# A change to a kernel

A Trainium2 kernel in raw Bass. Each change is traced through the code before it is run; then its result is given, and at the end why.

## The inputs

From the reference program:

~~~python
D_MODEL = 1024
BATCH = 1
SEQ = 512
DEPTH = 1
SB_HEADS = 8
SB_HEAD_DIM = 64
SB_WIDTH = SB_HEADS * SB_HEAD_DIM
Q_BLOCK = 128
CONV_WIDTH = D_MODEL // 2
CONV_K = 3
MEM_LEN = 256
MEM_HEADS = 4
MEM_HEAD_DIM = D_MODEL // MEM_HEADS
FFN_HIDDEN = -(-8 * D_MODEL // (3 * 256)) * 256
EPS = 1e-6
IN_SPLITS = (SB_WIDTH, SB_WIDTH, SB_WIDTH, CONV_WIDTH, CONV_WIDTH, CONV_WIDTH, D_MODEL, D_MODEL)
IN_WIDTH = sum(IN_SPLITS)
GRID_W = 64
CTX_LEN = 256
N_MIXERS = 2
N_MOD = 6
NORM_EPS = 1e-6
NA_HEADS = 16
NA_HEAD_DIM = D_MODEL // NA_HEADS
NA_WIN_H = 8
NA_WIN_W = 16
HY_FILTER_WIDTH = 64
HY_EMB_DIM = 33
HY_BANDS = (HY_EMB_DIM - 1) // 2
HY_SHORT_WIDTH = 3
HY_DECAY_TARGET = 1e-2
HY_SHORT_DECAY_PCT = 0.3
HY_LONG_DECAY_PCT = 1.5
D_FF = 2816
FFN_CONV_WIDTH = 3
_drawn_inputs = setup_inputs
def setup_inputs(seed=0):
    out = dict(first_inputs(seed))
    for name, value in second_inputs(seed + 1).items():
        if name != "x":
            out[name + "_2"] = value
    return out
def setup_inputs(seed=0):
    import zlib
    import numpy as np
    out = dict(_drawn_inputs(seed))
    spreads = {}
    factors = {'norm_mem_q': 8.0,
     'norm_mem_kv': 7.546,
     'l0_norm1_2': 8.0,
     'l0_na_q_gain_2': 8.0,
     'l0_na_k_gain_2': 8.0,
     'l0_na_rpb_2': 8.0,
     'l0_ffn_conv_b_2': 29.532,
     'l0_norm2_2': 7.713}
    for name, (base, spread) in spreads.items():
        noise = np.random.default_rng([zlib.crc32(name.encode()), seed]).standard_normal(out[name].shape)
        drawn = base * np.exp(spread * noise) if base else spread * noise
        out[name] = __import__('jax').numpy.asarray(drawn.astype(out[name].dtype))
    for name, factor in factors.items():
        out[name] = (out[name] * factor).astype(out[name].dtype)
    return out
~~~

## The kernel

This version passes the check below. Parts that the changes do not touch are left out, as marked.

~~~python
from contextlib import ExitStack
import numpy as np
import concourse.bass as bass
from concourse import mybir
F32 = mybir.dt.float32
F32R = mybir.dt.float32r
ACT = mybir.ActivationFunctionType
ALU = mybir.AluOpType
AX = mybir.AxisListType
P = 128
SEQ, MEM, CTX, D = 512, 256, 256, 1024
KT = D // P
TT = SEQ // P
SB_HEADS, SB_DIM = 8, 64
MEM_HEADS, MEM_DIM = 4, 256
# ... lines 16 to 19 left out
NA_HEADS, NA_DIM, WIN_W = 16, 64, 16
EPS = 1e-6
NEG = -1.0e30
C_IDENT, C_TRI, C_ONES, C_MASK, C_ONE, C_EPS, C_HEADS, C_WIN = 0, 128, 256, 384, 512, 513, 514, 516
# ... lines 24 to 38 left out
        after = LAYERS[n + 1][2] if n + 1 < len(LAYERS) else 0
# ... lines 40 to 42 left out
def over(eng, n, base, body):
    if n <= 4:
        for i in range(n):
            body(i, (base + i) % 2, i == n - 1)
        return
    m = (n - 1) // 2 * 2
    with eng.Fori(0, m, 2) as i:
        body(i, base % 2, False)
        body(i + 1, (base + 1) % 2, False)
    for i in range(m, n):
        body(i, (base + i) % 2, i == n - 1)
# ... lines 54 to 82 left out
def program(nc, t, consts, out):
    tab = layer_table()
    n_units = sum(x[1] for x in tab.values())
    ctx = ExitStack()
    with ctx:
# ... lines 88 to 90 left out
        xT = place("xT", 0, [P, KT, SEQ])
        raw = [place(f"w_raw{s}", 4096 + 2048 * s, [P, 2048]) for s in range(2)]
        whi = [place(f"w_hi{s}", 8192 + 2048 * s, [P, 2048], F32R) for s in range(2)]
        wlo = [place(f"w_lo{s}", 12288 + 2048 * s, [P, 2048], F32R) for s in range(2)]
        h_hi = place("h_hi", 16384, [P, KT, SEQ], F32R)
        h_lo = place("h_lo", 20480, [P, KT, SEQ], F32R)
# ... lines 97 to 102 left out
        ident = cst[:, C_IDENT:C_IDENT + P]
        one = cst[:, C_ONE:C_ONE + 1]
        eps = cst[:, C_EPS:C_EPS + 1]
        r_ident, r_tri, r_ones, r_mask = (cstr[:, P * n:P * n + P] for n in range(4))
        r_heads = r_tri
        std = small[:, 0:4]
        rstd = small[:, 4:8]
# ... lines 110 to 121 left out
        tb = [place("tb0", G + 9728, [P, 512]), place("tb1", G + 24064, [P, 512])]
        tb3 = [tb[0], place("tb3", G + 11776, [P, 512])]
        sq = place("sq", G + 10240, [P, 2, SEQ])
        sqacc = place("sqacc", G + 11264, [P, SEQ])
# ... lines 126 to 184 left out
        modv = small[:, 72:136]
        gain1, gain2, gain1c = (small[:, x:x + 8] for x in (136, 144, 152))
# ... lines 187 to 191 left out
        q_hi = place("q_hi", G + 20480, [P, KT, SEQ], F32R)
        q_raw = place("q_raw", G + 4096, [P, KT, SEQ])
        q_lo = place("q_lo", G + 4096, [P, KT, SEQ], F32R)
# ... lines 195 to 216 left out
        bias = [place(f"bias{b}", G + 2048 + 1024 * b, [P, 4, 256]) for b in range(2)]
# ... lines 218 to 232 left out
        ps = ctx.enter_context(nc.psum_tensor("ps", [P, 8, 512], F32))
        def bank(n, cols=512):
            return ps[:, n, 0:cols]
        def sem(name):
            return ctx.enter_context(nc.semaphore(name))
        w_dma = [sem(f"w_dma{s}") for s in range(2)]
        w_hi, w_lo, pe_done, evac = sem("w_hi"), sem("w_lo"), sem("pe_done"), sem("evac")
# ... lines 240 to 245 left out
        stat_ps, std_done, rstd_done, r_ps = sem("stat_ps"), sem("std_done"), sem("rstd_done"), sem("r_ps")
        ht, hhi, hlo = sem("ht"), sem("hhi"), sem("hlo")
        x_sq, x_acc, eps_sq_done = sem("x_sq"), sem("x_acc"), sem("eps_sq_done")
# ... lines 249 to 269 left out
        xfin, hc_t, hc_h, hc_l = sem("xfin"), sem("hc_t"), sem("hc_h"), sem("hc_l")
# ... lines 271 to 281 left out
        np_ps, np_h, np_l, no_ps, no_hi, no_lo = (sem(n) for n in ("np_ps", "np_h", "np_l", "no_ps", "no_hi", "no_lo"))
# ... lines 283 to 290 left out
        squares_of = dict(mix=sq_mix, mem_o=sq, down1=sq, na_o=sq)
        sums_of = dict(mix=sqacc_mix, mem_o=sqacc, down1=sqacc, na_o=sqacc)
        def head_job(i):
            if 1 <= i <= 4:
                return dict(n=i - 1, j=i - 1, context=True, raw=k_raw[(i - 1) % 2], sq=ksq, sq_hi=ksq_hi, sq_lo=ksq_lo, rs=krs)
            if 5 <= i <= 8:
                return dict(n=i - 1, j=i - 5, context=False, sq=qsq, sq_hi=qsq_hi, sq_lo=qsq_lo, rs=qrs)
# ... lines 298 to 301 left out
        NA_G = 4 * NA_HEADS
# ... lines 303 to 309 left out
            return kv[:, 2 * j:2 * j + 2, 512 * half:512 * half + 512]
        def context_stacks(j, half):
            return kv[:, 2 * j:2 * j + 2, 1024:1536].rearrange("p a (r c) -> p a r c", c=64)[:, :, :, 32 * half:32 * half + 32]
        def values_of(a):
            return 0 if a == 0 else 1 + (a - 1) % 2
        def spill_values(eng, i, x, taus=range(TT), context=True):
            cols = slice(256 * i, 256 * i + 256)
            src, done = ((vo_hi[i // 3], v_spill_hi[i]), (vo_lo[i // 3], v_spill_lo[i]))[x]
            for tau in taus:
                to = v_scr[x, 256 * tau:256 * tau + 256, cols].rearrange("(q r w) f -> r w q f", q=4, r=2)
                for r in range(2):
# ... lines 321 to 326 stand in the diff
            return x.rearrange("p (t r c) -> p t r c", t=TT, c=16)
        def strips_of_rows(x):
            return x.rearrange("p (r t c) -> p t r c", t=TT, c=16)
        def q_scaled(job):
            return (q_tmp if job["j"] < 3 else q_tmp_last)[:, :, :]
        VECTORS = [(rowsA, V_MIX, "norm_mix", 8), (rowsA, V_MQ, "norm_mem_q", 8), (rowsA, V_MKV, "norm_mem_kv", 8),
                   (rowsA, V_FFN, "norm_ffn", 8), (rowsA, V_FIN, "norm_final", 8), (rowsA, V_N1, "l0_norm1_2", 8),
                   (rowsA, V_N2, "l0_norm2_2", 8), (rowsA, V_CONV, "conv_w", 12), (rowsA, V_C, "c_2", 8),
                   (rowsA, V_CC, "c_ctx_2", 8), (rowsA, V_CB, "l0_ffn_conv_b_2", 22),
                   (rowsB, V_BMOD, "l0_b_mod_2", 48), (rowsB, V_CW, "l0_ffn_conv_w_2", 66)]
        def vector_loads(eng):
# ... lines 338 to 348 left out
        def _(sp):
# ... lines 350 to 352 left out
            def load(u, s, parts):
                if not isinstance(u, int) or u >= 2:
                    sp.wait_ge(w_lo, u - 1)
                for dst, src in parts:
                    sp.dma_start(dst, src).then_inc(w_dma[s], 16)
            def weights(name):
                return t[name].rearrange("l (k p) n -> p (l k) n", p=P)
            def pair_layer(name, w, col0=0, after_first=None):
                b, n, _, _ = tab[name]
                def body(i, s, last):
                    dst = raw[s][:, :].rearrange("p (k n) -> p k n", n=256)
                    load(b + i, s, [(dst[:, 4 * g:4 * g + 4, :], w[:, 4 * g:4 * g + 4, at(i * 256 + col0, 256)])
                                    for g in range(2)])
                    if after_first and i == 0:
                        after_first()
                over(sp, n, b, body)
            def two_layer(name, w, col_a, col_b):
                b, n, _, _ = tab[name]
                def body(i, s, last):
                    dst = raw[s][:, :].rearrange("p (k n) -> p k n", n=256)
                    load(b + i, s, [(dst[:, :, 128 * g:128 * g + 128], w[:, :, at(i * 128 + c, 128)])
                                    for g, c in enumerate((col_a, col_b))])
                over(sp, n, b, body)
# ... lines 376 to 460 left out
            for head in range(1, NA_HEADS - 2):
# ... lines 462 to 466 left out
                if head % 2 == 0:
                    a = head // 2 + 1
                    values_spilled(a // 2)
                    if a >= 3:
                        sp.wait_ge(no_ps, 2 * a - 2)
# ... lines 472 to 489 left out
        def _(act):
            act.dma_start(cst[:, :], consts).then_inc(cst_in, 16)
            def split_w(u, s, size):
                act.wait_ge(w_dma[s], 16 * u + (32 if s == 0 else 16))
                if not isinstance(u, int) or u >= 2:
                    act.wait_ge(pe_done, u - 1)
                act.activation(whi[s][:, 0:size], raw[s][:, 0:size], ACT.Copy).then_inc(w_hi, 1)
            def next_split(name, i, s, last):
                b, _, size, after = tab[name]
                if not last or after:
                    split_w(b + i + 1, 1 - s, after if last else size)
            def norm_std(n):
                act.wait_ge(stat_ps, n + 1)
                act.activation(std, bank(7)[:, 0:4], ACT.Sqrt, bias=eps, scale=1.0 / D).then_inc(std_done, 1)
            def high_parts(n, ks=range(KT)):
                for k in ks:
                    act.wait_ge(ht, KT * n + k + 1)
                    act.activation(h_hi[:, k, :], tb[k % 2][:, :], ACT.Copy).then_inc(hhi, 1)
# ... lines 508 to 529 left out
            for i in range(n):
# ... lines 531 to 533 left out
                for m in range(2):
                    act.activation(qk_hi[:, 2 * i + m, :], bank(2 * s + m), ACT.Copy,
                                   scale=SB_DIM ** -0.5 if i < 2 else 1.0).then_inc(split_hi, 1)
# ... lines 537 to 592 left out
            def mod_multiply(name, i):
# ... lines 594 to 600 left out
                for k in range(KT):
                    last = act.activation(mod_tmp[:, k, :], mod_raw[c % 2][:, k, :], ACT.Copy,
                                          scale=silu_c[:, 8 * vec + k:8 * vec + k + 1])
                last.then_inc(mod_mul, 1)
            def squares(name, per, after=None, walk=over):
                b, n, _, _ = tab[name]
                sq = squares_of[name]
                def body(i, s, last):
                    next_split(name, i, s, last)
                    mod_multiply(name, i)
                    act.wait_ge(evac, b + i + 1)
                    for m in range(per):
                        act.activation(sq[:, at(m if per == 2 else s, 1), :], xT[:, at(i * per + m), :],
                                       ACT.Square).then_inc(x_sq, 1)
                    if after:
                        after(i)
                walk(act, n, b, body)
# ... lines 618 to 640 left out
            def mem_q_high(i):
# ... lines 642 to 645 left out
                for m in range(2):
                    act.activation(qm_hi[i % 2][:, m, :], bank(2 * (u % 2) + m), ACT.Copy,
                                   scale=MEM_DIM ** -0.5).then_inc(split_hi, 1)
# ... lines 649 to 698 left out
            def x_squares(i):
                for m in range(2):
                    act.activation(sq[:, m, :], xT[:, 2 * i + m, :], ACT.Square).then_inc(x_sq, 1)
            def x_gain_high(i):
                for k in (2 * i, 2 * i + 1):
                    act.activation(xg_hi[:, k, :], xT[:, k, :], ACT.Copy, scale=vcol(V_FFN + k)).then_inc(hhi, 1)
# ... lines 705 to 715 left out
            def up(name, count):
                b, n, _, _ = tab[name]
                def body(i, s, last):
# ... lines 719 to 724 left out
                    act.activation(a_hi[:, at(i), :], af[:, at(s), :], ACT.Copy).then_inc(a_hi_done, 1)
# ... lines 726 to 735 left out
            for i in range(n):
# ... lines 737 to 739 left out
                act.activation(sq[:, i % 2, :], xT[:, i, :], ACT.Square).then_inc(x_sq, 1)
                act.activation(sq_fin[:, i % 2, :], xT[:, i, :], ACT.Square, scale=vcol(V_FIN + i)).then_inc(x_sq, 1)
                if i == 5:
                    act.wait_ge(hc_t, KT)
                    act.activation(hc_hi[:, :, :], ctxT[:, :, :], ACT.Copy).then_inc(hc_h, 1)
            next_split("na_qkv", 0, tab["na_qkv"][0] % 2, False)
            act.wait_ge(eps_sq_done, 1)
            act.wait_ge(stat_ps, 3)
            act.activation(std, bank(7)[:, 0:4], ACT.Sqrt, bias=eps_sq, scale=1.0 / D).then_inc(std_done, 1)
            act.wait_ge(stat_ps, 4)
            act.activation(std0[:, 0:4], bank(2 * ((tab["na_qkv"][0] + 1) % 2))[:, 0:4], ACT.Sqrt, bias=eps, scale=1.0 / D).then_inc(std_done, 1)
            def high_parts_shifted(n, shift, tb):
                for k in range(KT):
                    act.wait_ge(ht, KT * (n - 1) + k + 1)
                    act.activation(h_hi[:, k, :], tb[k % 2][:, :], ACT.Identity,
                                   bias=modv[:, shift + k:shift + k + 1]).then_inc(hhi, 1)
# ... lines 756 to 763 left out
            def na_out(head):
                a, half = divmod(head, 2)
                act.wait_ge(no_ps, head + 1)
                rows = slice(64 * half, 64 * half + 64)
                act.activation(q_hi[rows, a, :].rearrange("p (r t c) -> p t r c", t=4, c=16),
                               bank(6 + half)[0:64, :].rearrange("p (t r c) -> p t r c", t=4, r=8), ACT.Copy).then_inc(no_hi, 1)
            def head_squares(i, job):
                act.wait_ge(evac, tab["na_qkv"][0] + i)
                x = slice(2 * job["j"], 2 * job["j"] + 2)
                if job["context"]:
                    act.activation(job["sq"][:, :].rearrange("p (a n) -> p a n", a=2), job["raw"][:, :, :], ACT.Square).then_inc(hn_sq, 1)
                else:
                    act.activation(job["sq"][:, :].rearrange("p (a n) -> p a n", a=2), q_raw[:, x, :], ACT.Square).then_inc(hn_sq, 1)
            def head_squares_high(job):
# ... lines 778 to 780 left out
                act.activation(job["sq_hi"][:, :], job["sq"][:, :], ACT.Copy).then_inc(hn_sh, 1)
# ... lines 782 to 794 left out
            def head_factors(i, job):
                act.wait_ge(hn_ps, job["n"] + 1)
                if job["context"]:
                    act.activation(job["rs"][:, 0:1024].rearrange("p (a n) -> p a n", a=2), ps[:, 6:8, :],
                                   ACT.Ln, bias=eps, scale=1.0 / NA_DIM)
                    last = act.activation(job["rs"][:, 1024:1536], bank(sums_bank(i)), ACT.Ln, bias=eps, scale=1.0 / NA_DIM)
                else:
                    last = act.activation(job["rs"][:, :].rearrange("p (a n) -> p a n", a=2), ps[:, 6:8, :],
                                          ACT.Ln, bias=eps, scale=1.0 / NA_DIM)
                last.then_inc(hn_sd, 1)
                act.wait_ge(hn_sd, job["n"] + 1)
                act.activation(job["rs"][:, :], job["rs"][:, :], ACT.Exp, scale=-0.5).then_inc(hn_rd, 1)
            b, n, _, _ = tab["na_qkv"]
            for i in range(n):
# ... lines 809 to 813 left out
                if i:
                    next_split("na_qkv", i, s, i == n - 1)
# ... lines 816 to 821 left out
                if i >= 8:
# ... lines 823 to 838 left out
                    act.activation(to[:, 4:6, :], bank(4 + s).rearrange("p (q n) -> p q n", q=2), ACT.Copy).then_inc(vo_done, 1)
                    act.wait_ge(pe_done, b + i + 1)
                    act.activation(to[:, 0:4, :], v_banks(s), ACT.Copy).then_inc(vo_done, 1)
                if i == 9:
                    act.preload_act_table(ACT.Exp)
            for g in range(NA_G):
                if 2 < g + 2 < NA_G:
                    na_exp(g + 2)
                act.wait_ge(np_ps, g + 1)
                act.activation(np_hi[:, g % 2, :], bank(prob_bank(g)), ACT.Copy).then_inc(np_h, 1)
                if g % 4 == 1 and g > 4:
# ... lines 850 to 859 stand in the diff
                    if split:
                        next_split(name, i, s, last)
                    act.wait_ge(pe_done, b + i + 1)
                    act.activation(gs[:, at(s), 1:1 + SEQ], ps[:, 2 * s + 1:2 * s + 2, :], ACT.Copy).then_inc(gs_done, 1)
                    act.wait_ge(gc_step, 3 * i + (3 * count + 3))
                    act.activation(gl[:, at(s), :], gc[:, at(s), :], ACT.Gelu, bias=vecA[:, at(i + (V_CB + count))]).then_inc(gl_done, 1)
                    act.wait_ge(gf_done, i + (count + 1))
                    act.activation(an_hi[:, at(i), :], gf[:, at(s), :], ACT.Copy).then_inc(ga_hi, 1)
                first_apart(act, n, b, body, not count)
            up_conv("nup0", 0)
            b, n, _, _ = tab["ndown0"]
            over(act, n, b, lambda i, s, last: next_split("ndown0", i, s, last))
            up_conv("nup1", FH)
            b, n, _, _ = tab["ndown1"]
            over(act, n, b, lambda i, s, last: next_split("ndown1", i, s, last))
        @block.vector
        def _(dve):
            v = nc.vector
            def split_w(u, s, size):
                dve.wait_ge(w_hi, u + 1)
                v.tensor_tensor(wlo[s][:, 0:size], raw[s][:, 0:size], whi[s][:, 0:size].bitcast(F32),
                                ALU.subtract).then_inc(w_lo, 1)
            def next_split(name, i, s, last):
                b, _, size, after = tab[name]
                if not last or after:
                    split_w(b + i + 1, 1 - s, after if last else size)
            def low(out, full, high):
                return v.tensor_tensor(out, full, high.bitcast(F32), ALU.subtract)
            def norm_apply(n, gain, ks=range(KT)):
                def lo(k):
                    dve.wait_ge(hhi, KT * n + k + 1)
                    low(h_lo[:, k, :], tb[k % 2][:, :], h_hi[:, k, :]).then_inc(hlo, 1)
                for k in ks:
                    if k >= 2:
                        dve.wait_ge(hlo, KT * n + k - 1)
                    v.scalar_tensor_tensor(tb[k % 2][:, :], xT[:, k, :], vcol(gain + k), bank(6),
                                           ALU.mult, ALU.mult).then_inc(ht, 1)
                    if k > ks[0]:
                        lo(k - 1)
                lo(ks[-1])
            def norm_rstd(n):
                dve.wait_ge(std_done, n + 1)
                v.reciprocal(rstd, std).then_inc(rstd_done, 1)
            def norm_spread(n):
                dve.wait_ge(r_ps, n + 2)
            dve.wait_ge(std_x, 1)
            v.reciprocal(rstd0[:, 0:4], std0[:, 0:4]).then_inc(rstd_x, 1)
            for k in range(0, KT, 2):
                dve.wait_ge(xT_ps, KT * (TT - 1) + k + 1)
                v.tensor_copy(xT[:, k, :], bank(k)).then_inc(xT_dve, 1)
# ... lines 910 to 917 left out
            dve.wait_ge(r_ps, 1)
# ... lines 919 to 936 left out
            def sb_softplus(g):
                dve.wait_ge(z_ln, g + 1)
                v.scalar_tensor_tensor(sbT[:, :], sb_scores, 0.0, sbT[:, :], ALU.max, ALU.add).then_inc(sp_done, 1)
# ... lines 940 to 948 left out
            for i in range(SB_HEADS):
# ... lines 950 to 954 left out
                dve.wait_ge(pe_done, b + i + 1)
# ... lines 956 to 966 left out
            for i in range(n):
# ... lines 968 to 973 left out
                v.tensor_tensor(c[:, 2:2 + SEQ], bank(2 * s + 1), usb[:, i % 2, :], ALU.mult).then_inc(evac, 1)
                dve.wait_ge(evac, b + i + 1)
                v.tensor_scalar(cv[:, i, :], c[:, 2:2 + SEQ], vcol(V_CONV + 8 + i), None, ALU.mult).then_inc(conv_step, 1)
                for tap in (1, 0):
                    dve.wait_ge(conv_step, 3 * i + 2 - tap)
                    v.scalar_tensor_tensor(cv[:, i, :], c[:, tap:tap + SEQ], vcol(V_CONV + 4 * tap + i), cv[:, i, :],
                                           ALU.mult, ALU.add).then_inc(conv_step, 1)
            dve.wait_ge(conv_step, 12)
            b, n, _, _ = tab["conv_gate"]
            for i in range(n):
                s = (b + i) % 2
                next_split("conv_gate", i, s, i == n - 1)
                dve.wait_ge(pe_done, b + i + 1)
# ... lines 987 to 997 left out
            for i in range(n):
                s = (b + i) % 2
                next_split("branch", i, s, i == n - 1)
                dve.wait_ge(pe_done, b + i + 1)
# ... lines 1002 to 1008 left out
                for m in range(2):
                    j = 2 * i + m
                    dve.wait_ge(br_step, j + 1)
                    v.tensor_tensor(mg[:, m, :], mg[:, m, :], mt[:, m, :], ALU.add).then_inc(mg_done, 1)
# ... lines 1013 to 1017 left out
            def mod_sum(name, i):
# ... lines 1019 to 1022 left out
                v.tensor_tensor(mod_tmp[:, 0:4, :], mod_tmp[:, 0:4, :], mod_tmp[:, 4:8, :], ALU.add).then_inc(mod_step, 1)
                dve.wait_ge(mod_step, 3 * j + 1)
                v.tensor_tensor(mod_tmp[:, 0:2, :], mod_tmp[:, 0:2, :], mod_tmp[:, 2:4, :], ALU.add).then_inc(mod_step, 1)
# ... lines 1026 to 1028 left out
                v.tensor_tensor(mod_acc[j % 2][:, :], mod_tmp[:, 0, :], mod_tmp[:, 1, :], ALU.add).then_inc(mod_step, 1)
            def context_vectors():
                dve.wait_ge(mod_ps, 16)
                v.tensor_tensor(modv[:, 48:64], bank(4)[:, 0:16], vecB[:, V_BMOD:V_BMOD + 16], ALU.add).then_inc(mod_sb, 1)
                dve.wait_ge(mod_sb, 1)
                v.scalar_tensor_tensor(gain1c, modv[:, 56:64], 1.0, vecA[:, V_N1:V_N1 + 8], ALU.add, ALU.mult).then_inc(mod_vec, 1)
                dve.wait_ge(mod_vec, 1)
                for k in range(KT):
                    v.tensor_scalar(ctxT[:, k, :], ctxT[:, k, :], gain1c[:, k:k + 1], modv[:, 48 + k:49 + k],
                                    ALU.mult, ALU.add).then_inc(hc_t, 1)
# ... lines 1039 to 1048 left out
            def update(name, per, norm=None, gate=None, after=None, walk=over):
                b, n, _, _ = tab[name]
                sq, sqacc = squares_of.get(name), sums_of.get(name)
                def body(i, s, last):
                    next_split(name, i, s, last)
                    mod_sum(name, i)
                    dve.wait_ge(pe_done, b + i + 1)
                    for m in range(per):
                        x = xT[:, at(i * per + m), :]
                        y = ps[:, 2 * s + m:2 * s + m + 1, :]
                        if gate is None:
                            r = v.tensor_tensor(x, x, y, ALU.add)
                        else:
                            r = v.scalar_tensor_tensor(x, y, modv[:, at(i * per + (gate + m))], x, ALU.mult, ALU.add)
                    r.then_inc(evac, 1)
                    for m in range(0 if norm is None else per):
                        dve.wait_ge(x_sq, i * per + (KT * norm + m + 1))
                        dve.wait_ge(x_acc, i * per + ((KT + 1) * norm + m + 1))
                        v.tensor_tensor(sqacc[:, :], sqacc[:, :], sq[:, m if per == 2 else s, :], ALU.add).then_inc(x_acc, 1)
                    if after:
                        after(i)
                if norm is not None:
                    v.memset(sqacc[:, :], 0.0).then_inc(x_acc, 1)
                walk(dve, n, b, body)
# ... lines 1073 to 1198 left out
            def up(name, count):
                b, n, _, _ = tab[name]
                def body(i, s, last):
# ... lines 1202 to 1204 left out
                    dve.wait_ge(pe_done, b + i + 1)
                    v.tensor_tensor(sg[:, at(s), :], ps[:, 2 * s:2 * s + 1, :], r_ffn[:, :, :], ALU.mult).then_inc(gate_scaled, 1)
                    v.tensor_tensor(af[:, at(s), :], ps[:, 2 * s + 1:2 * s + 2, :], r_ffn[:, :, :], ALU.mult).then_inc(up_scaled, 1)
                    dve.wait_ge(up_scaled, count + i + 1)
                    dve.wait_ge(silu_done, count + i + 1)
                    v.tensor_tensor(af[:, at(s), :], af[:, at(s), :], sg[:, at(s), :], ALU.mult).then_inc(af_done, 1)
# ... lines 1211 to 1216 left out
            v.tensor_copy(r_heads.rearrange("p (h n) -> p h n", h=2), cst[:, C_HEADS:C_HEADS + 2].rearrange("p (h o) -> p h o", o=1)
                          .to_broadcast([P, 2, 64])).then_inc(heads_done, 1)
            v.memset(eps_sq, EPS * EPS).then_inc(eps_sq_done, 1)
            v.memset(sqacc[:, :], 0.0).then_inc(x_acc, 1)
            v.memset(sqacc_fin[:, :], 0.0).then_inc(x_acc, 1)
            b, n, _, _ = tab["down1"]
            for i in range(n):
# ... lines 1224 to 1232 left out
                dve.wait_ge(pe_done, b + i + 1)
                v.tensor_tensor(xT[:, i, :], xT[:, i, :], bank(2 * ((b + i) % 2)), ALU.add).then_inc(evac, 1)
                for m, (total, part) in enumerate(((sqacc, sq), (sqacc_fin, sq_fin))):
                    dve.wait_ge(x_sq, 2 * KT + 2 * i + m + 1)
                    dve.wait_ge(x_acc, 2 * (KT + 1) + 2 * i + m + 2)
                    v.tensor_tensor(total[:, :], total[:, :], part[:, i % 2, :], ALU.add).then_inc(x_acc, 1)
            next_split("na_qkv", 0, tab["na_qkv"][0] % 2, False)
            dve.wait_ge(std_done, 3)
            v.reciprocal(rstd, std).then_inc(rstd_done, 1)
            dve.wait_ge(std_done, 4)
            v.reciprocal(rstd0[:, 0:4], std0[:, 0:4]).then_inc(rstd_done, 1)
            norm_spread(2)
            def norm_apply_shifted(n, gain, shift, tb):
                def lo(k):
                    dve.wait_ge(hhi, KT * n + k + 1)
                    v.scalar_tensor_tensor(h_lo[:, k, :], tb[k % 2][:, :], modv[:, shift + k:shift + k + 1],
                                           h_hi[:, k, :].bitcast(F32), ALU.add, ALU.subtract).then_inc(hlo, 1)
                for k in range(KT):
                    if k >= 2:
                        dve.wait_ge(hlo, KT * n + k - 1)
                    v.scalar_tensor_tensor(tb[k % 2][:, :], xT[:, k, :], gain[:, k:k + 1], bank(6),
                                           ALU.mult, ALU.mult).then_inc(ht, 1)
                    if k:
                        lo(k - 1)
                lo(KT - 1)
            norm_apply_shifted(3, gain1, 0, tb3)
            def na_den_step(g):
                dve.wait_ge(ns_exp, g + 1)
                v.reciprocal(na_rden[:, g % 4:g % 4 + 1], na_den[:, g % 4:g % 4 + 1]).then_inc(ns_rden, 1)
            def na_out(head):
# ... lines 1263 to 1269 left out
                v.tensor_tensor(q_lo[rows, a, :].rearrange("p (r t c) -> p t r c", t=4, c=16),
                                bank(6 + half)[0:64, :].rearrange("p (t r c) -> p t r c", t=4, r=8),
                                q_hi[rows, a, :].bitcast(F32).rearrange("p (r t c) -> p t r c", t=4, c=16),
                                ALU.subtract).then_inc(no_lo, 1)
            def na_max(g):
# ... lines 1275 to 1280 left out
                v.tensor_tensor_reduce(out=o, in0=o, in1=bias[head % 2][:, kind:4:3 - kind, :], scale=1.0, scalar=3.0e38,
                                       op0=ALU.add, op1=ALU.min, accum_out=na_nmax[:, tau:tau + 1]).then_inc(ns_max, 1)
            def head_apply(job):
# ... lines 1284 to 1287 left out
                std = job["rs"][:, :].rearrange("p (a n) -> p a n", a=2)
                if job["context"]:
                    last = v.scalar_tensor_tensor(job["raw"][:, :, :], job["raw"][:, :, :], vcol(V_KG), std, ALU.mult, ALU.mult)
# ... lines 1291 to 1293 left out
            def head_squares_low(job):
                dve.wait_ge(hn_sh, job["n"] + 1)
                low(job["sq_lo"][:, :], job["sq"][:, :], job["sq_hi"][:, :]).then_inc(hn_sl, 1)
# ... lines 1297 to 1311 left out
            for i in range(n):
# ... lines 1313 to 1318 left out
                if i:
                    next_split("na_qkv", i, s, i == n - 1)
# ... lines 1321 to 1325 left out
                if i in (9, 10):
                    dve.wait_ge(r_ps, 5)
                    for k in range(4 * i - 36, 4 * i - 32):
                        v.scalar_tensor_tensor(xT[:, k, :], xT[:, k, :], vcol(V_FIN + k), bank(7), ALU.mult, ALU.mult).then_inc(xfin, 1)
# ... lines 1330 to 1345 left out
                else:
                    dve.wait_ge(pe_done, b + i + 1)
# ... lines 1348 to 1357 left out
                else:
                    dve.wait_ge(hn_lo, i - 1)
                    v.tensor_copy(q_raw[:, j:j + 2, :], x_banks).then_inc(evac, 1)
            for g in range(NA_G):
                if 1 < g + 1 < NA_G:
                    na_den_step(g + 1)
                if g + 3 < NA_G:
                    na_max(g + 3)
                dve.wait_ge(np_h, g + 1)
                low(np_lo[:, g % 2, :], bank(prob_bank(g)), np_hi[:, g % 2, :]).then_inc(np_l, 1)
                if g % 4 == 1 and g > 4:
# ... lines 1369 to 1381 stand in the diff
                def body(i, s, last, split=True):
                    if split:
                        next_split(name, i, s, last)
                    g = gs[:, at(s), :]
                    c = gc[:, at(s), :]
                    dve.wait_ge(gs_done, i + (count + 1))
                    v.tensor_scalar(c, g[:, :, 0:SEQ], vecB[:, at(i + (V_CW + count))], None, ALU.mult).then_inc(gc_step, 1)
                    for tap in (1, 2):
                        dve.wait_ge(gc_step, 3 * i + (3 * count + tap))
                        v.scalar_tensor_tensor(c, g[:, :, tap:tap + SEQ], vecB[:, at(i + (V_CW + count + FT * tap))], c,
                                               ALU.mult, ALU.add).then_inc(gc_step, 1)
                    dve.wait_ge(gl_done, i + (count + 1))
                    v.tensor_tensor(gf[:, at(s), :], ps[:, 2 * s:2 * s + 1, :], gl[:, at(s), :], ALU.mult).then_inc(gf_done, 1)
# ... lines 1395 to 1397 left out
            up_conv("nup0", 0)
            update("ndown0", 1, gate=40)
            up_conv("nup1", FH)
            update("ndown1", 1, gate=40)
# ... lines 1402 to 1405 left out
        def _(pe):
            mm = nc.tensor.matmul
            def product(o, w_h, w_l, x_h, x_l, first, last, **kw):
                mm(o, w_h, x_h, start=first, stop=False, **kw)
                mm(o, w_h, x_l, start=False, stop=False, **kw)
                return mm(o, w_l, x_h, start=False, stop=last, **kw)
            def unit(u):
                pe.wait_ge(w_lo, u + 1)
                if not isinstance(u, int) or u >= 2:
                    pe.wait_ge(evac, u - 1)
            def pair_unit(u, s, x_h, x_l, cols=SEQ, arrive=None):
                unit(u)
                for k in range(KT):
                    if arrive:
                        arrive(k)
                    for m in range(2):
                        w = slice(256 * k + 128 * m, 256 * k + 128 * m + 128)
                        last = product(bank(2 * s + m, cols), whi[s][:, w], wlo[s][:, w], x_h[:, k, :], x_l[:, k, :],
                                       k == 0, k == KT - 1)
                last.then_inc(pe_done, 1)
            def pair_layer(name, x_h, x_l, cols=SEQ, arrive=None):
                b, n, _, _ = tab[name]
                if arrive:
                    pair_unit(b, b % 2, x_h, x_l, cols, arrive)
                    if n <= 4:
                        for i in range(1, n):
                            pair_unit(b + i, (b + i) % 2, x_h, x_l, cols)
                    else:
                        over(pe, n - 1, b + 1, lambda i, s, last: pair_unit(b + 1 + i, s, x_h, x_l, cols))
                else:
                    over(pe, n, b, lambda i, s, last: pair_unit(b + i, s, x_h, x_l, cols))
            def down_layer(name, source, a_hi):
                b, n, _, _ = tab[name]
                def body(i, s, last, follow=False):
# ... lines 1440 to 1446 left out
                    r.then_inc(pe_done, 1)
                body(0, b % 2, False, follow=True)
                over(pe, n - 1, b + 1, lambda i, s, last: body(i + 1, s, last))
            def norm_stats(n, acc):
                pe.wait_ge(x_acc, acc)
                for q in range(TT):
                    last = mm(bank(7)[:, q:q + 1], (sqacc if n else sqacc_mix)[:, q * P:q * P + P], one, start=True, stop=True)
                last.then_inc(stat_ps, 1)
            def norm_spread(n):
                pe.wait_ge(rstd_done, n + 1)
                for q in range(TT):
                    last = nc.tensor.transpose(bank(6)[:, q * P:q * P + P], rstd[:, q:q + 1].to_broadcast([P, P]), ident)
                last.then_inc(r_ps, 1)
# ... lines 1460 to 1467 left out
            for n in range(TT):
                pe.wait_ge(x_in[n], 16)
                for k in range(KT):
                    nc.tensor.transpose(bank(k)[:, n * P:n * P + P], xn[:, n, k * P:k * P + P], ident).then_inc(xT_ps, 1)
# ... lines 1472 to 1475 left out
            last.then_inc(r_ps, 1)
            pe.wait_ge(xT_act, 4)
            pe.wait_ge(vec_in, 16 * 17)
            nc.tensor.transpose(bank(0)[:, 0:NA_ROWS], rowsA[0:NA_ROWS, :], ident[0:NA_ROWS, 0:NA_ROWS]).then_inc(vec_T, 1)
            nc.tensor.transpose(bank(1)[:, 0:NB_ROWS], rowsB[0:NB_ROWS, :], ident[0:NB_ROWS, 0:NB_ROWS]).then_inc(vec_T, 1)
            pe.wait_ge(vec_sb, 2)
            b, n, _, _ = tab["v"]
            for i in range(n):
                s = (b + i) % 2
                unit(b + i)
                for k in range(KT):
                    if i == 0:
                        pe.wait_ge(hlo, k + 1)
# ... lines 1489 to 1492 left out
                last.then_inc(pe_done, 1)
# ... lines 1494 to 1528 left out
            def beside(u, k0, k1, x_h=h_hi, x_l=h_lo):
# ... lines 1530 to 1536 left out
                if k1 == KT:
                    last.then_inc(pe_done, 1)
# ... lines 1539 to 1665 left out
            pair_unit(b, b % 2, xg_hi, xg_lo, arrive=lambda k: pe.wait_ge(hlo, 2 * KT + k + 1))
# ... lines 1667 to 1676 left out
            def down_unit(name, source, i):
# ... lines 1678 to 1686 left out
                r.then_inc(pe_done, 1)
# ... lines 1688 to 1706 left out
            pe.wait_ge(x_acc, 4 * (KT + 1))
# ... lines 1708 to 1711 left out
            last.then_inc(stat_ps, 1)
            for q in range(TT):
                last = mm(bank(2 * ((b + 1) % 2))[:, q:q + 1], sqacc[:, q * P:q * P + P], one, start=True, stop=True)
            last.then_inc(stat_ps, 1)
# ... lines 1716 to 1718 left out
            pe.wait_ge(rstd_done, 4)
# ... lines 1720 to 1737 left out
            def na_scores(g):
# ... lines 1739 to 1750 left out
                mm(o, qd[head % 2][:, 1, P * tau:P * tau + P], keys, start=False, stop=True).then_inc(ns_ps, 1)
# ... lines 1752 to 1758 left out
            def na_values(g):
# ... lines 1760 to 1763 left out
                if tau == 0:
                    if head % 2 == 0:
                        pe.wait_ge(vt_in[x], 32 * (1 if a == 0 else (a + 1) // 2))
                    if head >= 2:
                        pe.wait_ge(no_lo, head - 1)
                for c in range(4):
                    chunk = 2 * tau + c if c < 2 else 6 + c
                    last = product(bank(6 + head % 2)[0:64, tau * P:tau * P + P], vt_h[x][:, chunk, cols], vt_l[x][:, chunk, cols],
                                   np_hi[:, g % 2, c * P:c * P + P], np_lo[:, g % 2, c * P:c * P + P], c == 0, c == 3)
                if tau == 3:
                    last.then_inc(no_ps, 1)
            b, n, _, _ = tab["na_qkv"]
            pe.wait_ge(heads_done, 1)
            for i in range(n):
                s = (b + i) % 2
                unit(b + i)
                if i >= 8:
                    value_chunks(s, 2, lambda c: bank(4 + s)[:, 256 * c:256 * c + 256], hc_hi, hc_lo).then_inc(vc_ps, 1)
                for k in range(KT):
                    if i == 0:
                        pe.wait_ge(hlo, 3 * KT + k + 1)
                    if i >= 8:
                        last = value_chunks(s, TT, lambda q: ps[:, 2 * s + q // 2, 256 * (q % 2):256 * (q % 2) + 256],
                                            h_hi, h_lo, (k,))
                    for m in range(2 if i < 8 else 0):
                        w = slice(256 * k + 128 * m, 256 * k + 128 * m + 128)
                        last = product(bank(2 * s + m), whi[s][:, w], wlo[s][:, w], h_hi[:, k, :], h_lo[:, k, :],
# ... lines 1791 to 1798 left out
                    if i == 9 and k == 2:
                        pe.wait_ge(hn_sd, 8)
                        for q in range(TT):
                            r = nc.tensor.transpose(bank(7)[:, q * P:q * P + P], rstd0[:, q:q + 1].to_broadcast([P, P]), ident)
                        r.then_inc(r_ps, 1)
                if i in (2, 3):
                    pe.wait_ge(hn_sd, i - 1)
                if i in (2, 3):
                    last = context_part(b + i, s)
                last.then_inc(pe_done, 1)
            for g in range(NA_G):
                na_transpose(g)
                if g == 0:
                    pe.wait_ge(evac, b + n)
                    na_scores(3)
                if g + 4 < NA_G:
                    na_scores(g + 4)
# ... lines 1816 to 1825 stand in the diff
            pe.wait_ge(evac, n_units)
            for n in range(TT):
                for k in range(KT):
                    last = nc.tensor.transpose(bank(2 * n + k // 4)[:, (k % 4) * P:(k % 4) * P + P],
                                               xT[:, k, n * P:n * P + P], ident)
                    if k % 4 == 3:
                        last.then_inc(out_T, 1)
        @block.gpsimd
        def _(pool):
            pool.memset(rpb_pad[:, :, :], 0.0).then_inc(rpb_zero, 1)
            pool.wait_ge(rpb_zero, 1)
            pool.dma_start(rpb_pad[:, :, 17:48], t["l0_na_rpb_2"].rearrange("h a c -> (h a) c")
# ... lines 1838 to 1845 left out
            for row in range(GRID_H):
                pool.dma_start(bias_scr[row], bass.AP(rpb_scr, 16 + (7 - row) * 48, [[COPY, 16], [PITCH, NA_HEADS], [1, GRID_H * 48]])
# ... lines 1848 to 1855 left out
            for j in range(4):
                pool.wait_ge(hn_lo, 4 + j + 1)
                for x, src in enumerate((q_hi, q_lo)):
                    pool.dma_start(q_scr[x, 256 * j:256 * j + 256, :].rearrange("(m p) n -> p m n", p=P),
                                   src[:, 2 * j:2 * j + 2, :].bitcast(F32)).then_inc(q_spill if j < 3 else q_spill_last, 16)
            def build_bias(head, kind):
                if kind == 0:
                    pool.wait_ge(gb_in[head % 2], 16 * (head // 2 + 1))
                w = cst[:, C_WIN + 32 * kind:C_WIN + 32 * kind + 32].rearrange("p (o j) -> p o j", o=1).to_broadcast([P, 8, 32])
                x0 = 16 - 8 * kind
                r = pool.tensor_tensor(bias[head % 2][:, kind, :].rearrange("p (i j) -> p i j", i=8), w, gb[head % 2][:, :, x0:x0 + 32],
                                       ALU.subtract)
                if kind == 2:
                    r.then_inc(bias_done, 1)
            def normalise(g):
                pool.wait_ge(ns_rden, g + 1)
                pool.tensor_tensor(sc[:, g % 4, :], sc[:, g % 4, :], na_rden[:, g % 4:g % 4 + 1].to_broadcast([P, 512]),
                                   ALU.mult).then_inc(ns_norm, 1)
# ... lines 1874 to 1904 left out
~~~

## The check

Each version is built for the chip and then run in the instruction-level simulator with its race detector on. The run must end, and the outputs must be finite and agree with the reference within bounds. A version can fail by a data race, a semaphore race, a deadlock, NaN or inf, wrong values, a read of memory that it has not written, or a refusal by the build. The simulator fills memory that was never written with NaN and refuses most reads of bytes that still belong to an earlier tile.

## Change 1, to the kernel above

~~~diff
--- before.py
+++ after.py
@@ -321,6 +321,8 @@
                     eng.dma_start(to[r], src[64 * r + span[tau]:64 * r + span[tau] + 32, 0:4, :].bitcast(F32)).then_inc(done, 16)
             if context:
                 eng.dma_start(v_scr[x, 1024:1280, cols].rearrange("(q p) f -> p q f", p=P), src[:, 4:6, :].bitcast(F32)).then_inc(done, 16)
+        def token_half(h):
+            return slice(256 * h, 256 * h + 256)
         def grid(x):
             return x.rearrange("p (r c) -> p r c", c=GRID_W)
         def strips(x):
@@ -850,10 +852,47 @@
                     na_out(g // 4 - 1)
             na_out(NA_HEADS - 1)
             act.preload_act_table(ACT.Sqrt)
-            squares("na_o", 2)
-            next_split("nup0", 0, tab["nup0"][0] % 2, False)
-            norm_std(4)
-            high_parts_shifted(4, 24, tb)
+            b, n, _, _ = tab["na_o"]
+            for i in range(n - 1):
+                next_split("na_o", i, (b + i) % 2, False)
+                act.wait_ge(evac, b + i + 1)
+                for m in range(2):
+                    act.activation(sq[:, m, :], xT[:, 2 * i + m, :], ACT.Square).then_inc(x_sq, 1)
+            next_split("na_o", n - 1, (b + n - 1) % 2, True)
+            def half_squares(h):
+                if h:
+                    act.wait_ge(evac, b + n)
+                else:
+                    act.wait_ge(xfin, KT + 1)
+                for m in range(2):
+                    act.activation(sq[:, m, token_half(h)], xT[:, KT - 2 + m, token_half(h)], ACT.Square).then_inc(x_sq, 1)
+            def half_std(h):
+                act.wait_ge(stat_ps, 5 + h)
+                act.activation(std[:, 2 * h:2 * h + 2], bank(7)[:, 2 * h:2 * h + 2], ACT.Sqrt, bias=eps, scale=1.0 / D).then_inc(std_done, 1)
+            def half_high(h, ks):
+                for k in ks:
+                    act.wait_ge(ht, KT * (3 + h) + k + 1)
+                    act.activation(h_hi[:, k, token_half(h)], tb[k % 2][:, token_half(h)], ACT.Identity,
+                                   bias=modv[:, 24 + k:25 + k]).then_inc(hhi, 1)
+            def second_unit_high(part):
+                u, x = tab["nup0"][0] + 1, slice(1024 * part, 1024 * part + 1024)
+                if part == 0:
+                    act.wait_ge(w_dma[u % 2], 16 * u + (32 if u % 2 == 0 else 16))
+                    act.wait_ge(pe_done, u - 1)
+                r = act.activation(whi[u % 2][:, x], raw[u % 2][:, x], ACT.Copy)
+                if part:
+                    r.then_inc(w_hi, 1)
+            half_squares(0)
+            half_std(0)
+            half_high(0, range(3))
+            half_squares(1)
+            second_unit_high(0)
+            half_high(0, (3, 4))
+            half_std(1)
+            half_high(0, (5,))
+            second_unit_high(1)
+            half_high(0, (6, 7))
+            half_high(1, range(KT))
             def up_conv(name, count):
                 b, n, _, _ = tab[name]
                 def body(i, s, last, split=True):
@@ -1369,13 +1408,60 @@
                     na_out(g // 4 - 1)
             na_out(NA_HEADS - 1)
             dve.wait_ge(xfin, KT)
-            update("na_o", 2, 4, gate=16)
-            next_split("nup0", 0, tab["nup0"][0] % 2, False)
+            v.memset(sqacc[:, :], 0.0).then_inc(x_acc, 1)
+            b, n, _, _ = tab["na_o"]
+            def na_o_add(i, x):
+                s = (b + i) % 2
+                for m in range(2):
+                    y = xT[:, 2 * i + m, x]
+                    r = v.scalar_tensor_tensor(y, bank(2 * s + m)[:, x], modv[:, 16 + 2 * i + m:17 + 2 * i + m], y, ALU.mult, ALU.add)
+                return r
+            def na_o_sums(done, x):
+                for m in range(2):
+                    dve.wait_ge(x_sq, 4 * KT + done + m + 1)
+                    dve.wait_ge(x_acc, 4 * (KT + 1) + done + m + 1)
+                    v.tensor_tensor(sqacc[:, x], sqacc[:, x], sq[:, m, x], ALU.add).then_inc(x_acc, 1)
+            for i in range(n - 1):
+                next_split("na_o", i, (b + i) % 2, False)
+                dve.wait_ge(pe_done, b + i + 1)
+                na_o_add(i, slice(0, SEQ)).then_inc(evac, 1)
+                na_o_sums(2 * i, slice(0, SEQ))
+            next_split("na_o", n - 1, (b + n - 1) % 2, True)
+            def half_rstd(h):
+                dve.wait_ge(std_done, 5 + h)
+                v.reciprocal(rstd[:, 2 * h:2 * h + 2], std[:, 2 * h:2 * h + 2]).then_inc(rstd_done, 1)
+            def half_low(h, k):
+                dve.wait_ge(hhi, KT * (4 + h) + k + 1)
+                v.scalar_tensor_tensor(h_lo[:, k, token_half(h)], tb[k % 2][:, token_half(h)], modv[:, 24 + k:25 + k],
+                                       h_hi[:, k, token_half(h)].bitcast(F32), ALU.add, ALU.subtract).then_inc(hlo, 1)
+            def half_apply(h, ks):
+                for k in ks:
+                    if k == 0:
+                        dve.wait_ge(r_ps, 6 + h)
+                    if k >= 2:
+                        dve.wait_ge(hlo, KT * (4 + h) + k - 1)
+                    v.scalar_tensor_tensor(tb[k % 2][:, token_half(h)], xT[:, k, token_half(h)], gain2[:, k:k + 1],
+                                           bank(6 - h)[:, token_half(h)], ALU.mult, ALU.mult).then_inc(ht, 1)
+                    if k:
+                        half_low(h, k - 1)
+            dve.wait_ge(no_ps, NA_HEADS + 1)
+            na_o_add(n - 1, token_half(0)).then_inc(xfin, 1)
+            na_o_sums(KT - 2, token_half(0))
+            half_rstd(0)
+            half_apply(0, range(3))
+            dve.wait_ge(pe_done, b + n)
+            na_o_add(n - 1, token_half(1)).then_inc(evac, 1)
+            half_apply(0, (3,))
+            na_o_sums(KT, token_half(1))
+            half_apply(0, (4, 5))
+            half_rstd(1)
+            half_apply(0, (6, 7))
+            half_low(0, KT - 1)
             v.memset(gs[:, :, 0:1], 0.0).then_inc(gs_zero, 1)
             v.memset(gs[:, :, SEQ + 1:SEQ + 2], 0.0).then_inc(gs_zero, 1)
-            norm_rstd(4)
-            norm_spread(4)
-            norm_apply_shifted(4, gain2, 24, tb)
+            half_apply(1, range(KT))
+            half_low(1, KT - 1)
+            next_split("nup0", 0, tab["nup0"][0] % 2, False)
             dve.wait_ge(gs_zero, 2)
             def up_conv(name, count):
                 b, n, _, _ = tab[name]
@@ -1816,10 +1902,48 @@
                 if g:
                     na_values(g - 1)
             na_values(NA_G - 1)
-            pair_layer("na_o", q_hi, q_lo, arrive=lambda k: pe.wait_ge(no_lo, 2 * k + 2))
-            norm_stats(4, 45)
-            norm_spread(4)
-            pair_layer("nup0", h_hi, h_lo, arrive=lambda k: pe.wait_ge(hlo, 4 * KT + k + 1))
+            def half_stats(h):
+                pe.wait_ge(x_acc, 4 * (KT + 1) + KT + 1 + 2 * h)
+                for q in (2 * h, 2 * h + 1):
+                    last = mm(bank(7)[:, q:q + 1], sqacc[:, q * P:q * P + P], one, start=True, stop=True)
+                last.then_inc(stat_ps, 1)
+            def half_spread(h):
+                pe.wait_ge(rstd_done, 5 + h)
+                for q in (2 * h, 2 * h + 1):
+                    last = nc.tensor.transpose(bank(6 - h)[:, q * P:q * P + P], rstd[:, q:q + 1].to_broadcast([P, P]), ident)
+                last.then_inc(r_ps, 1)
+            def half_unit(u, h, x_h, x_l, at_k):
+                s = u % 2
+                for k in range(KT):
+                    at_k(k)
+                    for m in range(2):
+                        w = slice(256 * k + 128 * m, 256 * k + 128 * m + 128)
+                        last = product(bank(2 * s + m)[:, token_half(h)], whi[s][:, w], wlo[s][:, w], x_h[:, k, token_half(h)],
+                                       x_l[:, k, token_half(h)], k == 0, k == KT - 1, skip_group_check=True)
+                return last
+            def first_half_norm(k):
+                if k == 4:
+                    half_stats(0)
+                if k == 7:
+                    half_spread(0)
+            def first_half_up(k):
+                pe.wait_ge(hlo, 4 * KT + k + 1)
+                if k == 5:
+                    half_stats(1)
+                if k == 7:
+                    half_spread(1)
+            b, n, _, _ = tab["na_o"]
+            pair_unit(b, b % 2, q_hi, q_lo, arrive=lambda k: pe.wait_ge(no_lo, 2 * k + 2))
+            for i in range(1, n - 1):
+                pair_unit(b + i, (b + i) % 2, q_hi, q_lo)
+            unit(b + n - 1)
+            half_unit(b + n - 1, 0, q_hi, q_lo, lambda k: None).then_inc(no_ps, 1)
+            half_unit(b + n - 1, 1, q_hi, q_lo, first_half_norm).then_inc(pe_done, 1)
+            b, n, _, _ = tab["nup0"]
+            unit(b)
+            half_unit(b, 0, h_hi, h_lo, first_half_up)
+            half_unit(b, 1, h_hi, h_lo, lambda k: pe.wait_ge(hlo, 5 * KT + k + 1)).then_inc(pe_done, 1)
+            over(pe, n - 1, b + 1, lambda i, s, last: pair_unit(b + 1 + i, s, h_hi, h_lo))
             down_layer("ndown0", "nup0", an_hi)
             pair_layer("nup1", h_hi, h_lo)
             down_layer("ndown1", "nup1", an_hi)
~~~

### Trace

**Step 1. The hunks.**
- H1 adds `token_half(h)`, columns 0:256 or 256:512.
- H2 (ACT) replaces `squares`, the nup0 split, `norm_std(4)` and `high_parts_shifted(4…)` with half-width pieces. It touches `sq`, `std`, bank 7, `tb`, `h_hi`, `whi`, and the semaphores `x_sq`, `std_done`, `hhi`, `w_hi`, `xfin`.
- H3 (DVE) replaces `update("na_o")` and norm 4 with halves. It touches `xT`, `sqacc`, `rstd`, `tb`, `h_lo`, banks 2s, 2s+1, 6 and 5, and `evac`, `xfin`, `x_acc`, `rstd_done`, `ht`, `hlo`. The nup0 low split moves to the end.
- H4 (PE) adds half units, half statistics in bank 7, spreads in banks 6 and 5, and an extra `no_ps` increment.

**Step 2. Sums and squares counts.** The old `norm_stats(4, 45)` puts `x_acc` at 36 before the memset, which makes 37. The three full units have `done` = 0, 2, 4. The first add waits for 36+0+0+1 = 37, and the last of the six leaves 43. `na_o_sums(6, half 0)` waits for 43 and 44 and leaves 45. `half_stats(0)` waits for 36+8+1 = 45. `na_o_sums(8, half 1)` waits for 45 and 46 and leaves 47, the value `half_stats(1)` wants. `x_sq` starts at 32, and half 0 waits for 39 and 40, half 1 for 41 and 42. ACT produces exactly 6+2+2. These agree.

**Step 3. The borrowed semaphores.** `dve.wait_ge(xfin, KT)` precedes the add that raises `xfin` to 9, and ACT waits for `KT + 1` = 9. `no_ps` is 16 after the heads, and the first half unit makes 17, which DVE awaits as `NA_HEADS + 1`. The full-unit wait `evac, b + i + 1` remains for i = 0..2. Does `half_squares(0)` overwrite `sq` before DVE has read unit 2? DVE raises `xfin` to 9 after those sums, and each of those sums incremented `x_acc`. The last of them is a read of `sq` that the later `xfin` add follows on a strict FIFO queue. That order holds.

**Step 4. The last na_o unit in PSUM.** PE ends half 0 with `.then_inc(no_ps, 1)` and goes straight to half 1, which writes columns 256:512 of banks 2s and 2s+1. DVE, after `no_ps` 17, runs `na_o_add(n - 1, token_half(0))`, reading columns 0:256 of those banks. Bytes are disjoint, but the Trainium skill's PSUM page says two engines in one bank × quadrant collide even at disjoint columns. PE's first wait in half 1 is at k == 4, so k = 0..3 can overlap the read. This is a bank conflict on the chip. Whether the simulator's detector works by bank or by bytes is not settled by the printed lines. The second `start=True` clears only bits, and half 0 is already complete, so its data stays.

**Step 5. Bank 7 and spreads.** `half_std(0)` reads bank 7 columns 0:2 before ACT issues `half_squares(1)`. `half_stats(1)` needs sums of those later squares, so the bank 7 accesses are ordered. The spreads use bank 6 and bank 5, so DVE's reads of bank 6 do not meet the second spread. `r_ps` goes from 5 to 6 and 7, matching `6 + h`.

**Step 6. Half 0 of norm 4 up to the stall question.** `hlo` starts at 4·KT = 32, as the old `arrive` count shows. DVE runs in this order:
- `half_apply(0, range(3))`: applies k = 0, 1, 2 and lows 0, 1. `hlo` = 34.
- wait `pe_done, b + n`, then the half 1 add with `evac`.
- `half_apply(0, (3,))`: low 2. `hlo` = 35.
- `na_o_sums(KT, token_half(1))`: `x_acc` = 47.
- `half_apply(0, (4, 5))`: applies 4 and 5, lows 3 and 4. `hlo` = 37.
- `half_rstd(1)`: waits for `std_done` 6.
- `half_apply(0, (6, 7))`: its k = 6 trip performs low 5, which gives `hlo` = 38.

The waits on `pe_done, b + n` can be met: PE needs `half_stats(0)` (`x_acc` 45) and `half_spread(0)` (`rstd_done` 5), both produced earlier by DVE.

**Step 7. Who gives `std_done` 6?** ACT's `half_std(1)`, after `act.wait_ge(stat_ps, 5 + h)` = 6. ACT reaches it after `half_high(0, (3, 4))`, whose `ht` counts are available. `stat_ps` stood at 4, `half_stats(0)` made 5, and only `half_stats(1)` makes 6.

**Step 8. When does PE issue `half_stats(1)`?** In `first_half_up(k)` the first line is `pe.wait_ge(hlo, 4 * KT + k + 1)`, and only then `if k == 5: half_stats(1)`. At k = 4 the wait is 37, met by low 4. At k = 5 the wait is 32+5+1 = 38. That needs low 5. Low 5 stands behind `half_rstd(1)` on DVE. It also needs `hhi` from `half_high(0, (5,))`, which stands after `half_std(1)` on ACT.

The cycle is: PE waits for `hlo` 38; DVE, at 37, waits for `std_done` 6; ACT waits for `stat_ps` 6; PE would give that after its wait. Could another increment supply `hlo` 38? `half_low` calls are the remaining producers in this stretch and all follow on DVE. The base cannot be 33, because `half_apply` at k = 2 waits for `hlo` 33 as the sign that low 0 is done. The cycle closes on every schedule.

**Step 9. Remaining places.** Unit nup0's first low part comes from `next_split("na_o", n - 1, …, True)`, so `unit(b)` passes. The moved low split of unit b+1 waits for `w_hi`, raised once by `second_unit_high(1)`. `second_unit_high(0)` waits for `pe_done, u - 1`, which is b+n of na_o, reachable before the stall. The new operands are slices inside existing buffers, and h = 1 uses other `tb` columns than h = 0.

**Step 10. Weighing.** Two faults stand. The bank overlap of step 4 comes earlier in time, but it depends on timing and on bank granularity in the detector. The wait cycle of step 8 is certain from the printed counts. The forecast is a hang at k = 5 of the first half unit of nup0, with a bank conflict report as the alternative.

Verdict before the run: it deadlocks (chance of passing: 3 in 100).

### Result

The version failed with a data race.

~~~text
PsumBankConflict: PSUM bank conflict (core 0): DVE READ(ps) and the earlier PE WRITE(ps) both use PSUM bank 2, partitions 0-31, and nothing orders them: the earlier instruction is PE instruction #7077 and engine DVE is only synchronized with PE instructions through #7058.
Prior Instruction I-12955 :  PE Matmult out=[dt.float32@ps_set+1280:[[4096, 128], [1, 256]]] in=[dt.float32r@q_hi_121_set+1792:[[4096, 128], [1, 256]], dt.float32r@w_hi1_53_set+768:[[2048, 128], [1, 128]]] start_tensor_calc=False stop_tensor_calc=False tile_size=(128, 128) tile_position=(0, 0) 
Current Instruction I-4709 : DVE TensorScalarPtr wait:S[no_ps]>=17 out=[dt.float32@xT_49_set+3072:[[4096, 128], [1, 256]]] in=[dt.float32@ps_set+1024:[[4096, 128], [1, 256]], dt.float32@small_62_set+94:[[432, 128], [1, 1]], dt.float32@xT_49_set+3072:[[4096, 128], [1, 256]]] op0=AluOpType.mult reverse0=False op1=AluOpType.add reverse1=False apply_transpose=False is_tensor_scalar_addr=False is_scalar_tensor_tensor=True is_tensor_tensor_scan=False negate_second_output=False 
~~~

## Trying a fix

Step 4 found it: PE #7077 writes bank 2 columns 256:512 (`+1280`) while DVE, released by `no_ps` 17 and synchronized only through #7058, reads columns 0:256 (`+1024`). Half 1 needs other banks, 4 and 5, keeping the overlap. Step 8's wait cycle also needs `half_stats(1)` moved.

~~~diff
--- before.py
+++ after.py
@@ -1411,9 +1411,9 @@
             v.memset(sqacc[:, :], 0.0).then_inc(x_acc, 1)
             b, n, _, _ = tab["na_o"]
-            def na_o_add(i, x):
-                s = (b + i) % 2
+            def na_o_add(i, x, o=None):
+                o = 2 * ((b + i) % 2) if o is None else o
                 for m in range(2):
                     y = xT[:, 2 * i + m, x]
-                    r = v.scalar_tensor_tensor(y, bank(2 * s + m)[:, x], modv[:, 16 + 2 * i + m:17 + 2 * i + m], y, ALU.mult, ALU.add)
+                    r = v.scalar_tensor_tensor(y, bank(o + m)[:, x], modv[:, 16 + 2 * i + m:17 + 2 * i + m], y, ALU.mult, ALU.add)
                 return r
             def na_o_sums(done, x):
@@ -1451,5 +1451,5 @@
             half_apply(0, range(3))
             dve.wait_ge(pe_done, b + n)
-            na_o_add(n - 1, token_half(1)).then_inc(evac, 1)
+            na_o_add(n - 1, token_half(1), 4).then_inc(evac, 1)
             half_apply(0, (3,))
             na_o_sums(KT, token_half(1))
@@ -1913,11 +1913,12 @@
                     last = nc.tensor.transpose(bank(6 - h)[:, q * P:q * P + P], rstd[:, q:q + 1].to_broadcast([P, P]), ident)
                 last.then_inc(r_ps, 1)
-            def half_unit(u, h, x_h, x_l, at_k):
+            def half_unit(u, h, x_h, x_l, at_k, o=None):
                 s = u % 2
+                o = 2 * s if o is None else o
                 for k in range(KT):
                     at_k(k)
                     for m in range(2):
                         w = slice(256 * k + 128 * m, 256 * k + 128 * m + 128)
-                        last = product(bank(2 * s + m)[:, token_half(h)], whi[s][:, w], wlo[s][:, w], x_h[:, k, token_half(h)],
+                        last = product(bank(o + m)[:, token_half(h)], whi[s][:, w], wlo[s][:, w], x_h[:, k, token_half(h)],
                                        x_l[:, k, token_half(h)], k == 0, k == KT - 1, skip_group_check=True)
                 return last
@@ -1929,5 +1930,5 @@
             def first_half_up(k):
                 pe.wait_ge(hlo, 4 * KT + k + 1)
-                if k == 5:
+                if k == 4:
                     half_stats(1)
                 if k == 7:
@@ -1939,5 +1940,5 @@
             unit(b + n - 1)
             half_unit(b + n - 1, 0, q_hi, q_lo, lambda k: None).then_inc(no_ps, 1)
-            half_unit(b + n - 1, 1, q_hi, q_lo, first_half_norm).then_inc(pe_done, 1)
+            half_unit(b + n - 1, 1, q_hi, q_lo, first_half_norm, 4).then_inc(pe_done, 1)
             b, n, _, _ = tab["nup0"]
             unit(b)
~~~

Half 0 stays in banks 2 and 3 and half 1 goes to 4 and 5, so the read shares no bank with PE. `half_spread(1)` reuses bank 5 only after `x_acc` 47, which follows the half 1 add. At k = 4 PE needs `hlo` 37, available before `half_rstd(1)`, so the cycle opens. The main risk is an unprinted user of banks 4 and 5, likely the attention probabilities, whose reads should precede na_o. A hidden storage overlap is also possible. Chance of passing: 77 in 100.

The patched version passed the check.

The run confirms that the patched version passes, though it was not run on a chip. The separate banks cure the conflict and keep the overlap of halves; the price is two more banks in use during the last na_o unit. The move of `half_stats(1)` to `k == 4` opens the wait cycle by the printed counts, but no run tested it alone. The forecast's user of banks 4 and 5 is a guess at left-out lines.

## Why change 1 failed

The Trainium skill's PSUM page decides it: a TensorE write and a VectorE read need ordering per bank and quadrant, even at disjoint columns. Before the change DVE read a unit only after `pe_done`, raised by its last matmul, and `unit` kept PE off those banks until `evac`. On a chip, overlapping accesses would do harm: the skill reports measured collisions with an error status and wrong reads.

The second fault has its own rule: a wait must not stand before the work that its producer needs.

The trace in hindsight. Step 4 found the exact pair but left it open: "Whether the simulator's detector works by bank or by bytes is not settled". The result settles it: the message names a bank, for accesses at disjoint columns, and the failure is classed as a data race. The page that step 4 itself cites already gives the rule by bank, so the pair should have been counted as a certain fault.

Step 10 then ranked it below the hang because it "depends on timing". The checker asks whether anything orders the pair. Nothing does for k = 0..3, where `first_half_norm` has no wait, and this place precedes nup0, so it is met first.

Steps 6 to 8 recount correctly. That hang follows from the printed code but was never seen in a run, since the race stopped the first one and the patch removed both faults together. In the patched version `half_stats(1)` stands at `k == 4`, after the wait for `hlo` 37. DVE reaches both that count and `x_acc` 47 before `half_rstd(1)`.

To carry over. When a PSUM result is split into column halves so that one half is read while the matmuls of the other run, check that the halves lie in different banks or that a semaphore orders them. Rank an unordered bank pair ahead of a hang that lies later in program order.
